# A change to a kernel

A Trainium2 kernel in raw Bass for eight cores. Each change is traced through the code before it is run; then its result is given, and at the end why.

## The inputs

From the reference program:

~~~python
D_MODEL = 1024
BATCH = 8
SEQ = 2048
DEPTH = 1
CHUNK = 128
A_GROUPS = 8
A_GROUP_DIM = D_MODEL // A_GROUPS
A_WIDTH = A_GROUPS * A_GROUP_DIM
B_HEADS = 16
B_HEAD_DIM = D_MODEL // B_HEADS
B_WIDTH = B_HEADS * B_HEAD_DIM
DILATED_PATTERNS = ((128, 1), (512, 4), (2048, 16))
N_BRANCHES = 2
D_FF = 4 * D_MODEL
EPS = 1e-6
IN_SPLITS = (A_WIDTH, 2 * A_WIDTH, 2 * A_WIDTH + B_WIDTH, 2 * A_WIDTH + 2 * B_WIDTH,
             2 * A_WIDTH + 3 * B_WIDTH, 2 * A_WIDTH + 3 * B_WIDTH + D_MODEL)
IN_COLS = 2 * A_WIDTH + 3 * B_WIDTH + N_BRANCHES * D_MODEL
kernel_name = "hybrid_gmlp_dilated_alibi_block"
def setup_inputs(seed: int = 0) -> dict:
    key = jax.random.key(seed)
    ks = jax.random.split(key, 20)
    f32 = jnp.float32
    def nrm(k, shape, scale):
        return jax.random.normal(k, shape, f32) * scale
    def gain(k, n):
        return 1.0 + nrm(k, (DEPTH, n), 0.02)
    return {
        "x": nrm(ks[0], (BATCH, SEQ, D_MODEL), 1.0),
        "norm_mix_pre": gain(ks[1], D_MODEL),
        "w_in": nrm(ks[2], (DEPTH, D_MODEL, IN_COLS), D_MODEL ** -0.5),
        "b_gate": nrm(ks[3], (DEPTH, N_BRANCHES, D_MODEL), 0.02),
        "ln_v_g": gain(ks[4], A_WIDTH),
        "ln_v_b": nrm(ks[5], (DEPTH, A_WIDTH), 0.02),
        "w_s": nrm(ks[6], (DEPTH, A_GROUPS, CHUNK, CHUNK), 0.5 * CHUNK ** -0.5),
        "b_s": 1.0 + nrm(ks[7], (DEPTH, A_GROUPS, CHUNK), 0.02),
        "w_a_proj": nrm(ks[8], (DEPTH, A_WIDTH, D_MODEL), A_WIDTH ** -0.5),
        "w_b_proj": nrm(ks[9], (DEPTH, B_WIDTH, D_MODEL), B_WIDTH ** -0.5),
        "w_out": nrm(ks[10], (DEPTH, D_MODEL, D_MODEL), D_MODEL ** -0.5),
        "norm_mix_post": gain(ks[11], D_MODEL),
        "norm_ffn_pre": gain(ks[12], D_MODEL),
        "w_ff1": nrm(ks[13], (DEPTH, D_MODEL, D_FF), D_MODEL ** -0.5),
        "w_ff2": nrm(ks[14], (DEPTH, D_FF, D_MODEL), D_FF ** -0.5),
        "norm_ffn_post": gain(ks[15], D_MODEL),
    }
~~~

## The kernel

This version passes the check below. Parts that the changes do not touch are left out, as marked.

~~~python
import math
from contextlib import ExitStack
import numpy as np
import ml_dtypes
import concourse.bass as bass
import concourse.mybir as mybir
from concourse.bass_utils import run_bass_kernel_spmd
F32 = mybir.dt.float32
BF16 = mybir.dt.bfloat16
AF = mybir.ActivationFunctionType
ALU = mybir.AluOpType
EPS = 1e-6
SEQ = 2048
DM = 1024
NCORES = 8
NHP = 8
class Key:
    __slots__ = ("name", "ivs", "rows", "lastw", "readers", "over")
    def __init__(self, name, ivs, rows):
        self.name, self.ivs, self.rows = name, ivs, rows
        self.lastw = None
        self.readers = []
        self.over = []
def _overlap(a, b):
    if a.rows[0] >= b.rows[1] or b.rows[0] >= a.rows[1]:
        return False
    i = j = 0
    while i < len(a.ivs) and j < len(b.ivs):
        if a.ivs[i][0] < b.ivs[j][1] and b.ivs[j][0] < a.ivs[i][1]:
            return True
        if a.ivs[i][1] <= b.ivs[j][1]:
            i += 1
        else:
            j += 1
    return False
def _covers(a, b):
    if a.rows[0] > b.rows[0] or a.rows[1] < b.rows[1]:
        return False
    i = 0
    for lo, hi in b.ivs:
        while i < len(a.ivs) and a.ivs[i][1] < hi:
            i += 1
        if i >= len(a.ivs) or a.ivs[i][0] > lo:
            return False
    return True
class Buf:
    def __init__(self, P, name, off, shape, dt):
        self.P, self.name, self.off = P, name, off
        self.shape = list(shape)
        self.es = 4 if dt == F32 else 2
        self.t = P.nc.alloc_sbuf_tensor_at("sb_" + name, [128] + self.shape, dt, offset=P.base + off)
        n = self.es
        for s in shape:
            n *= s
        self.size = n
        assert P.base + off + n <= P.nc.sbuf_usable_end, (name, off, n)
        self.cache = {}
    def __getitem__(self, idx):
        return self.t[idx]
    def key(self, *sel, rows=(0, 128)):
        sel = tuple(sel) + (None,) * (len(self.shape) - len(sel))
        c = (sel, rows)
        k = self.cache.get(c)
        if k is None:
            rng = []
            for s, n in zip(sel, self.shape):
                if s is None:
                    rng.append((0, n))
                elif isinstance(s, int):
                    rng.append((s, s + 1))
                else:
                    rng.append(s)
            strides = [1] * len(self.shape)
            for i in range(len(self.shape) - 2, -1, -1):
                strides[i] = strides[i + 1] * self.shape[i + 1]
            ivs = [(0, 1)]
            for (a, b), st, n in zip(rng, strides, self.shape):
                if (a, b) == (0, n):
                    ivs = [(lo * n, hi * n) for lo, hi in ivs]
                else:
                    ivs = [(x * n + a, x * n + b) for lo, hi in ivs for x in range(lo, hi)]
            merged = []
            for lo, hi in sorted(ivs):
                if merged and merged[-1][1] == lo:
                    merged[-1] = (merged[-1][0], hi)
                else:
                    merged.append((lo, hi))
            k = self.P.mkkey(f"{self.name}{sel}", [(self.off + lo * self.es, self.off + hi * self.es) for lo, hi in merged], rows)
            self.cache[c] = k
        return k
# ... lines 91 to 93 left out
class Plan:
    ENGS = ("pe", "act", "dve", "pool", "sp")
    def __init__(self, nc, es):
        self.nc, self.es = nc, es
        self.base = (nc.sbuf_base + 63) // 64 * 64
        self.ops = []
        self.keys = []
        self.named = {}
        self.chan_last = {}
        self.prio = 0.0
    def mkkey(self, name, ivs, rows=(0, 128)):
        k = Key(name, ivs, rows)
        for o in self.keys:
            if _overlap(k, o):
                k.over.append(o)
                o.over.append(k)
        self.keys.append(k)
        return k
    def nkey(self, name):
        k = self.named.get(name)
        if k is None:
            k = self.named[name] = Key(name, [], (0, 128))
        return k
    def bank(self, b):
        return self.nkey(("bank", b))
    def _add(self, eng, fns, cost, reads, writes, prio, nb=0, chan=None, lat=0.0, name=""):
# ... lines 120 to 122 left out
        o.prio = self.prio if prio is None else prio
        o.preds, o.order, o.succ = set(), set(), []
        isdma = nb > 0
        def need(p, raw):
            if p is None or p is o:
                return
            same = p.eng == eng and p.nb == 0 and not isdma
            if same and eng == "pe":
                o.order.add(p)
            else:
                o.preds.add(p)
# ... lines 134 to 159 left out
    def pe(self, mms, reads, banks, prio=None, name=""):
        cost = 0.0
        fns = []
        for (out, l, r, st, sp, n, slow) in mms:
            cost += max(n / 2400.0 + 0.0025, 0.050) * (0.85 if slow else 1.0)
            fns.append(lambda e, out=out, l=l, r=r, st=st, sp=sp:
                       e.matmul(out, lhsT=l, rhs=r, start=st, stop=sp, skip_group_check=True))
        return self._add("pe", fns, cost, reads, [self.bank(b) for b in banks], prio, lat=0.17, name=name)
    def tr(self, outs_ins, ident, reads, banks, prio=None, name=""):
        fns = [lambda e, a=a, b=b: e.transpose(out=a, in_=b, identity=ident) for a, b in outs_ins]
        return self._add("pe", fns, 0.06 * len(fns), reads, [self.bank(b) for b in banks], prio, lat=0.17, name=name)
    def act(self, fn, n, reads, writes, banks=(), prio=None, name="", acc=False):
        return self._add("act", [fn], (0.45 if acc else 0.23) + n / 1370.0, reads, list(writes) + [self.bank(b) for b in banks], prio, lat=0.02, name=name)
    def dve(self, fn, n, reads, writes, banks=(), prio=None, name="", rate=1):
        return self._add("dve", [fn], 0.1 + n / (870.0 * rate), reads, list(writes) + [self.bank(b) for b in banks], prio,
                         lat=0.04, name=name)
    def pool(self, fn, us, reads, writes, prio=None, name=""):
        return self._add("pool", [fn], us, reads, writes, prio, lat=0.05, name=name)
    def dma(self, q, fns, nbytes, chan, reads, writes, prio=None, name="", after=None, lat=2.0):
        if not isinstance(fns, (list, tuple)):
            fns = [fns]
        cost = (0.45 if q != "pool" else 0.7) * len(fns)
        o = self._add(q, list(fns), cost, reads, writes, prio, nb=nbytes, chan=chan, lat=lat, name=name)
        if after is not None:
            o.preds.add(after)
        return o
    def chain(self, ops):
        for a, b in zip(ops, ops[1:]):
            b.order.add(a)
# ... lines 189 to 252 left out
    def emit(self):
        nc = self.nc
        sems = {e: self.es.enter_context(nc.semaphore("s_" + e)) for e in self.ENGS}
        cnt = {e: 0 for e in self.ENGS}
        ccnt = {}
        for o in self.glob:
            if o.nb:
                c = o.chan
                if c not in sems:
                    sems[c] = self.es.enter_context(nc.semaphore("d_" + str(c)))
# ... lines 263 to 288 left out
        def replay(lst, e):
            for it in lst:
                if it[0] == "w":
                    e.wait_ge(it[1], it[2])
                else:
                    o = it[1]
                    for j, fn in enumerate(o.fns):
                        ins = fn(e)
                        if o.nb:
                            ins.then_inc(it[2], 16)
                        elif j == len(o.fns) - 1:
                            ins.then_inc(it[2], 1)
        with nc.Block() as block:
            @block.tensor
            def _(e):
                replay(lists["pe"], e)
            @block.scalar
            def _(e):
                replay(lists["act"], e)
            @block.vector
            def _(e):
                replay(lists["dve"], e)
            @block.gpsimd
            def _(e):
                replay(lists["pool"], e)
            @block.sync
            def _(e):
                replay(lists["sp"], e)
def build_nc():
    nc = bass.Bass("TRN2", target_bir_lowering=False)
    def din(name, shape, dt=F32):
        return nc.dram_tensor(name, list(shape), dt, kind="ExternalInput").ap()
# ... lines 321 to 336 left out
    out_d = nc.dram_tensor("out", [SEQ, DM], F32, kind="ExternalOutput").ap()
    vscr_d = nc.dram_tensor("v_scr", [4, 4, 128, 4, 384], BF16).ap()
    x1_d = nc.dram_tensor("x1_scr", [16, 128, DM], F32).ap()
    w1b_d = nc.dram_tensor("w1_bf", [16, 128, 2048], BF16).ap()
    w1c_d = nc.dram_tensor("w1_comb", [16, 128, 2048], BF16).ap()
    w2b_d = nc.dram_tensor("w2_bf", [4, 128, 8192], BF16).ap()
    w2c_d = nc.dram_tensor("w2_comb", [4, 128, 8192], BF16).ap()
    es = ExitStack()
    P = Plan(nc, es)
    psall = es.enter_context(nc.psum_tensor("pst", [128, 8, 512], F32))
    def ps(b):
        return psall[:, b, :]
    def psr(b, lo, hi):
        return psall[lo:hi, b, :]
    K = 1024
    def buf(name, off, shape, dt=BF16):
        return Buf(P, name, int(off), shape, dt)
    def toks(ap, i):
        c, a = i // 4, i % 4
        return ap.rearrange("(m r) d -> r m d", r=16)[c + 4 * a]
# ... lines 357 to 366 left out
    QT = [buf(f"QT{i}", (112 + 4 * i) * K, [2048]) for i in range(2)]
    KT = [buf(f"KT{i}", (120 + 4 * i) * K, [2048]) for i in range(2)]
# ... lines 369 to 373 left out
    EB = [buf(f"EB{i}", 160 * K + 2560 * i, [2, 640]) for i in range(2)]
# ... lines 375 to 379 left out
    NX, NXN = 8, 4
# ... lines 381 to 389 left out
    P.prio = -2000.0
# ... lines 391 to 398 left out
    def keep(n):
        return P.pe([(ps(2), warm[:, 0:128], warm[:], True, True, 512, False)] * n, [warm.key()], [2], prio=-3000.0)
    seq, gmm = [keep(6)], []
    for hf in range(2):
        gmm.append(P.pe([(ps(6 + hf), ones1[0:1, :], grow[0:1, 512 * hf:512 * hf + 512], True, True, 2048, False)], [ones1.key(), grow.key()],
                        [6 + hf]))
        P.dve(lambda e, hf=hf: e.tensor_copy(out=gbc[:, 512 * hf:512 * hf + 512], in_=ps(6 + hf)), 512, [],
              [gbc.key((512 * hf, 512 * hf + 512))], [6 + hf])
    def load_wqk(hp, prio, after=None):
        d = hp % 2 if hp < NHP - 1 else 2
        P.dma("pool", lambda e: e.dma_start(out=wqk[d][:].rearrange("p k c -> p (k c)"), in_=wqk_d[hp]), 1e6, f"wqk{d}", [],
              [wqk[d].key()], prio=prio, after=after)
    def load_eb(hp, prio, after=None):
        d = hp % 2
        P.dma("sp", lambda e: e.dma_start(out=EB[d][:].rearrange("p a c -> p (a c)"), in_=eb_d[hp]), 0.33e6, f"eb{d}", [], [EB[d].key()],
              prio=prio, after=after)
    def load_wv(pr, prio, after=None):
        d = pr % 2
        P.dma("pool", lambda e: e.dma_start(out=wvb[d][:].rearrange("p k c -> p (k c)"), in_=wv_d[pr]), 1e6, f"wvb{d}", [],
              [wvb[d].key()], prio=prio, after=after)
    nhalf = buf("nhalf", C0 + 1024, [4], F32)
    P.pool(lambda e: e.memset(nhalf[:], -0.5), 0.3, [], [nhalf.key()], prio=-3000)
    XORD = list(range(16))
# ... lines 422 to 431 left out
        P.pool(lambda e, i=i: e.tensor_scalar(out=stat[:, 16 + i:17 + i], in0=stat[:, i:i + 1], scalar1=1.0 / DM, scalar2=EPS, op0=ALU.mult,
                                              op1=ALU.add), 0.25, [ks], [kr], prio=pr)
        P.pool(lambda e, i=i: e.tensor_tensor(out=stat[:, 16 + i:17 + i], in0=stat[:, 16 + i:17 + i], in1=nhalf[:, 0:1], op=ALU.pow), 0.6,
               [kr, nhalf.key()], [kr], prio=pr)
        P.dve(lambda e, b=b, n=n, i=i: e.scalar_tensor_tensor(out=xn[n % NXN][:], in0=xt[b][:], scalar=stat[:, 16 + i:17 + i], in1=gbc[:],
                                                              op0=ALU.mult, op1=ALU.mult), 1024, [kx, kr, gbc.key()], [kn], prio=pr)
# ... lines 438 to 452 left out
        P.dve(lambda e, i=i: e.memset(stg[i][:, :, :, 64:128], 1.0), 2048, [], [stg[i].key()], prio=-1950 + i)
    T = 100.0
    pctr = [0]
    def pbank():
        pctr[0] += 1
        return 6 + pctr[0] % 2
    k0v = [[P.mkkey(f"KT0_{d}w{w}", [(KT0[d].off + 2 * (128 * b + 32 * w), KT0[d].off + 2 * (128 * b + 32 * w + 32)) for b in range(16)])
            for w in range(4)] for d in range(2)]
    def k0key(d, w):
        return k0v[d][w]
    first = []
    def proj_qk(hp, pos, only=range(8)):
# ... lines 465 to 489 left out
    def proj_v(pr, rng, pos):
        d = pr % 2
        for i2 in rng:
            P.prio = pos(i2)
            bk = pbank()
            mms = []
            for u in range(2):
                i = 2 * i2 + u
                for kc in range(8):
                    mms.append((ps(bk)[:, 256 * u:256 * u + 256], hT[:, kc, 128 * i:128 * i + 128], wvb[d][:, kc, :],
                                kc == 0 and u == 0, kc == 7, 256, False))
            first.append(P.pe(mms, [wvb[d].key(), hTt[2 * i2], hTt[2 * i2 + 1]], [bk]))
            o = stg[d][:, 2 * i2:2 * i2 + 2, :, :].rearrange("p t h (s c) -> p (t h) s c", s=3)[:, :, 0:3:2, :]
            P.dve(lambda e, bk=bk, o=o: e.tensor_copy(out=o, in_=ps(bk).rearrange("p (a s c) -> p a s c", a=4, s=2)), 512, [],
                  [stg[d].key((2 * i2, 2 * i2 + 2))], [bk])
            if i2 % 2 == 1:
                q = i2 // 2
                P.dma("sp", lambda e, q=q: e.dma_start(out=vscr_d[pr, q],
                                                       in_=stg[d][:, 4 * q:4 * q + 4, :, :].rearrange("p t h c -> p t (h c)")),
                      393e3, f"vs{d}_{q}", [stg[d].key((4 * q, 4 * q + 4))], [P.nkey(("vscr", pr, q))])
    def load_v(hp, prio):
        d, pr, hh = hp % 2, hp // 2, hp % 2
        src = vscr_d[pr].rearrange("c m a x -> (c m a) x")[:, 192 * hh:192 * hh + 192]
        rd = [P.nkey(("vscr", pr, q)) for q in range(4)]
        s0 = src.rearrange("(c b q) x -> c q b x", c=4, q=32)
        P.dma("sp", [lambda e, c=c: e.dma_start(out=V0[d][32 * c:32 * c + 32, :, :], in_=s0[c]) for c in range(4)], 786e3, f"v0_{d}", rd,
              [V0[d].key()], prio=prio)
        P.dma("sp", lambda e: e.dma_start(out=V1[d][:], in_=src.rearrange("(b p) x -> p b x", p=128)), 786e3, f"v1_{d}", rd, [V1[d].key()],
              prio=prio + 1)
    NCV = [3, 3, 2, 3, 3, 3, 3, 0]
    conv = []
    for g in range(16):
        conv.append(lambda g=g: P.dma("pool", lambda e: e.dma_start(out=w1b_d[g], in_=w1_d[g]), 1e6, f"cv{g % 2}", [],
                                      [P.nkey(("w1b", g))], after=anchor[0]))
    for h in range(4):
        for q in range(4):
            c = slice(2048 * h, 2048 * h + 2048)
            conv.append(lambda q=q, h=h, c=c: P.dma("pool", lambda e: e.dma_start(out=w2b_d[q][:, c], in_=w2_d[q][:, c]), 1e6, f"cv{q % 2}", [],
                                                    [P.nkey(("w2b", q, h))], after=anchor[0]))
    anchor = [None]
    pctr3 = [0]
    sctr, p0ctr, p12ctr, ectr, lctr = [0], [0], [0], [0], [0]
    def view(buf2, rows):
        return buf2[rows, :].rearrange("p (t m) -> p t m", m=128)
    def s_job(hp, p, blocks, prio):
        d = hp % 2
        P.prio = prio
# ... lines 537 to 539 left out
        for n, blk in enumerate(blocks):
            for hh in range(2):
                rows = slice(64 * hh, 64 * hh + 64)
                kv, qv = view(KT[d], rows), view(QT[d], rows)
                if p == 0:
# ... lines 545 to 547 left out
                    n0, nn = 256 * n, 16 * w
                elif p == 1:
                    c, m = blk
                    kk = KT1[d][rows, 512 * c + 128 * m:512 * c + 128 * m + 128]
# ... lines 552 to 559 left out
        W = n0 + nn
        if p == 2:
            ks = [KT[d].key((512 * (blocks[0] // 4), 512 * (blocks[0] // 4) + 512)), QT[d].key((512 * (blocks[0] // 4), 512 * (blocks[0] // 4) + 512))]
        elif p == 1:
            c = blocks[0][0]
            ks = [KT1[d].key((512 * c, 512 * c + 512)), QT[d].key((512 * c, 512 * c + 512))]
# ... lines 566 to 580 left out
        def mul(o, i0, i1, n):
            P.dve(lambda e: e.tensor_tensor(out=o, in0=i0, in1=i1, op=ALU.mult), n, rk, [pt.key()], rate=2, name="mask")
        if p == 2:
            f = lambda t: t[:, :, :].rearrange("p h (a q) -> p h a q", a=4)
# ... lines 585 to 595 left out
        return pt
    def pv_class(hp, c, p0t, p1t, p2t, prio):
        d, pr, hj = hp % 2, hp // 2, hp % 2
        sd = pr % 2
        bks = (4, 5)
        if hp >= 6:
            r = [(4, 5, 7)[(pctr3[0] + j) % 3] for j in range(2)]
            pctr3[0] += 2
            bks = tuple(r)
        if hp == NHP - 1 and c == 3:
            bks = (0, 1)
        P.prio = prio
        first = [True, True]
        def lhs(V, blk, hh):
            return V[:, blk, 64 * hh:64 * hh + 128]
        def out(hh, a0, an, m0, mn):
            o = ps(bks[hh]).rearrange("p (a m) -> p a m", a=4)
            return o[:, a0:a0 + an, m0:m0 + mn]
        for hs in (((0,), (1,)) if hp >= 6 else ((0, 1),)):
            bk = [bks[hh] for hh in hs]
            for j in range(8):
                mms = []
                for blk in (2 * j, 2 * j + 1):
                    w = 16 if blk < 15 else 8
                    for hh in hs:
                        r = p0t[j][:, hh, 256 * (blk % 2) + 4 * w * c:256 * (blk % 2) + 4 * w * c + 4 * w]
                        mms.append((out(hh, 0, 4, 8 * blk, w), lhs(V0[d], blk, hh), r.rearrange("p (a m) -> p a m", a=4), first[hh], False,
                                    4 * w, False))
                        first[hh] = False
                P.pe(mms, [V0[d].key(), p0t[j].key()], bk, name="pv0")
            for n2 in range(2):
                mms = []
                for m in (2 * n2, 2 * n2 + 1):
                    w = 64 if m < 3 else 32
                    for hh in hs:
                        r = p1t[n2][:, hh, 256 * (m % 2):256 * (m % 2) + 4 * w]
                        mms.append((out(hh, 0, 4, 32 * m, w), lhs(V1[d], 4 * c + m, hh), r.rearrange("p (a m) -> p a m", a=4), False, False,
                                    4 * w, False))
                P.pe(mms, [V1[d].key(), p1t[n2].key()], bk, name="pv1")
            mms = []
            for a in range(4):
                for hh in hs:
                    mms.append((ps(bks[hh])[:, 128 * a:128 * a + 128], stg[sd][:, 4 * c + a, hj, 64 * hh:64 * hh + 128],
                                p2t[:, hh, 128 * a:128 * a + 128], False, a == 3, 128, False))
            anchor[0] = P.pe(mms, [stg[sd].key((4 * c, 4 * c + 4)), p2t.key()], bk, name="pv2")
        P.prio = prio - 20
        lr = Lr[lctr[0] % 2]
        lctr[0] += 1
        for hh in range(2):
            lo = 64 * hh
            P.act(lambda e, hh=hh, lo=lo: e.activation(out=lr[lo:lo + 64, :], in_=psr(bks[hh], 64 - lo, 128 - lo), func=AF.Ln), 512, [],
                  [lr.key(rows=(lo, lo + 64))], [bks[hh]], name="ln")
        P.act(lambda e: e.activation(out=lr[:], in_=lr[:], func=AF.Exp, scale=-1.0), 512, [lr.key()], [lr.key()], name="rexp")
        for hh in range(2):
            lo = 64 * hh
            P.dve(lambda e, hh=hh, lo=lo: e.tensor_tensor(out=ybT[lo:lo + 64, hp, 512 * c:512 * c + 512], in0=psr(bks[hh], lo, lo + 64),
                                                          in1=lr[lo:lo + 64, :], op=ALU.mult), 512, [lr.key()],
                  [ybT.key(hp, (512 * c, 512 * c + 512), rows=(lo, lo + 64))], [bks[hh]], name="norm")
    seq += gmm
    for nm in ("w16 t0 w4 t1 w4 t2 w4 t3 w6 k0 t4 q0 t5 w4 t6 v0 t7 v1 k1 t8 q1 t9 t10 v2 t11 v3 k2 t12 q2 t13 t14 v4 t15 v5 "
               "k3 q3 v6 v7").split():
        n = int(nm[1:])
        if nm[0] == "w":
            seq.append(keep(n))
        elif nm[0] == "t":
            seq.append(trs[n])
        elif nm[0] == "v":
            proj_v(0, [n], lambda i: -1980.0 + 20 * i)
            seq.append(first[-1])
        else:
            proj_qk(0, lambda i, n: -1990.0 + 20 * i, [2 * n + (nm[0] == "q")])
            seq.append(first[-1])
    P.chain(seq)
    load_v(0, -1500.0)
    load_eb(0, -1600.0, gate[9])
    for hp in range(NHP):
        b0 = hp * T
        if hp < NHP - 1:
            load_eb(hp + 1, b0 - 10, anchor[0] or gate[15])
            if hp < NHP - 3:
                load_wqk(hp + 2, b0 + 60)
            elif hp == NHP - 3:
                load_wqk(hp + 2, b0 - 5, anchor[0])
            pv_ = hp // 2 + 1
            if pv_ < 4:
                if hp % 2 == 1 or hp == 0:
                    load_wv(pv_ if hp == 0 else pv_ + 1, b0 + 20, gate[15]) if (hp == 0 or pv_ + 1 < 4) else None
                proj_v(pv_, range(4) if hp % 2 == 0 else range(4, 8), lambda i, b0=b0: b0 - 15 + 15 * (i % 4))
        p0t = [s_job(hp, 0, [2 * j, 2 * j + 1], b0 + j * 5 - 15) for j in range(8)]
        for c in range(4):
            p1t = [s_job(hp, 1, [(c, 2 * n2), (c, 2 * n2 + 1)], b0 + (8 + 3 * c + n2) * 5 - 15) for n2 in range(2)]
            p2t = s_job(hp, 2, [4 * c + a for a in range(4)], b0 + (10 + 3 * c) * 5 - 15)
            pv_class(hp, c, p0t, p1t, p2t, b0 + (11 + 3 * c) * 5)
            if c >= 4 - NCV[hp]:
                P.prio = b0 + (11 + 3 * c) * 5 + 1
                conv.pop(0)()
            if c == 0 and hp < NHP - 1:
                proj_qk(hp + 1, lambda i, n, b0=b0, hp=hp: b0 + (12 if hp < 6 else 7) * i)
                load_v(hp + 1, b0 + (15 if hp % 2 == 0 else 40))
    gc = buf("gc", 64 * K, [16, 1024])
    yaT = buf("yaT", 96 * K, [8, 2048])
    wva = buf("wva", 144 * K, [8, 1024])
    wu = [buf(f"wu{i}", o * K, [8, 128]) for i, o in enumerate((132, 134, 140, 142, 128, 130, 136, 138))]
    Rx = buf("Rx", 160 * K, [8, 512], F32)
    wsTf = buf("wsTf", 176 * K, [1024], F32)
    BS = buf("BS", 180 * K, [1024], F32)
    wsT = buf("wsT", 184 * K, [8, 128])
    maskt = buf("maskt", 186 * K, [128], F32)
    onesf = buf("onesf", 186.5 * K, [128], F32)
    bst = [buf(f"bst{i}", 187 * K + 64 * i, [16], F32) for i in range(4)]
    epsc = buf("epsc", 187.5 * K, [16], F32)
    gv = [buf(f"gv{i}", (188 + 4 * i) * K, [1024], F32) for i in range(2)]
    hTc = [buf(f"hTc{i}", o * K, [8, 128]) for i, o in enumerate((64, 66, 68, 70, 92, 104, 160, 198, 200, 202))]
    tmpm = [buf(f"tmpm{i}", (196 + i) * K, [512]) for i in range(2)]
    M0 = 800.0
    P.prio = M0 - 100
    for q in range(4):
        P.dma("pool", lambda e, q=q: e.dma_start(out=wva[:, 2 * q:2 * q + 2, :].rearrange("p k c -> p (k c)"), in_=wva_d[q]), 1e6, f"wva{q}",
              [], [wva.key((2 * q, 2 * q + 2))], prio=M0 - 180 + q)
    P.dma("sp", lambda e: e.dma_start(out=wsTf[:], in_=wsT_d[:, :]), 0.5e6, "c3", [], [wsTf.key()])
    P.dma("sp", lambda e: e.dma_start(out=maskt[:], in_=mask_d[:, :]), 64e3, "c4", [], [maskt.key()])
    P.dma("sp", lambda e: e.dma_start(out=BS[:], in_=bs_d[0:1, :].partition_broadcast(128)), 0.5e6, "c5", [], [BS.key()])
    P.prio = M0 - 10
    P.dve(lambda e: e.tensor_scalar(out=small[:, bg_c:bg_c + 16], in0=small[:, bg_c:bg_c + 16], scalar1=0.5, scalar2=1.0, op0=ALU.mult,
                                    op1=ALU.mult), 16, [ksm], [ksm])
    P.pool(lambda e: e.memset(epsc[:], -0.5), 0.3, [], [epsc.key()])
    P.pool(lambda e: e.memset(onesf[:], 1.0), 0.3, [], [onesf.key()])
    NRAW = 7
    raw = [buf(f"raw{i}", o * K, [1024], F32) for i, o in enumerate((112, 120, 128, 136, 88, 100, 72))]
    lastexp = [o for o in P.ops if o.name == "rexp"][-1]
    def vbanks(n):
        if n < NRAW:
            return (6, 6)
        return {NRAW: (2, 3)}.get(n, (6, 7))
    def gslot(n):
        return (n + 6) % 16
    for n in range(16):
        P.prio = M0 + 4 * n
        hc = hTc[n if n < 7 else 7 + (n - 7) % 3]
        P.pool(lambda e, n=n, hc=hc: e.tensor_copy(out=hc[:].rearrange("p k (t m) -> p k t m", t=16),
                                                   in_=hT[:].rearrange("p k (t m) -> p k t m", t=16)[:, :, :, 8 * n:8 * n + 8]), 1.3,
               [hT.key()], [hc.key()], prio=M0 + 4 * n - (150 if n < 7 else 10))
        bb = vbanks(n)
        g_, b_ = gv[n % 2], bst[n % 4]
        for hf in range(2):
            P.pe([(ps(bb[hf]), hc[:, kc, :], wva[:, kc, 512 * hf:512 * hf + 512], kc == 0, kc == 7, 512, False) for kc in range(8)],
                 [hc.key(), wva.key()], [bb[hf]], name="va")
            if n < NRAW:
                r_ = raw[n]
                rk = r_.key((512 * hf, 512 * hf + 512))
                P.dve(lambda e, hf=hf, bb=bb, r_=r_: e.tensor_copy(out=r_[:, 512 * hf:512 * hf + 512], in_=ps(bb[hf])), 512, [], [rk], [bb[hf]])
                gl = P.act(lambda e, hf=hf, r_=r_, g_=g_: e.activation(out=g_[:, 512 * hf:512 * hf + 512], in_=r_[:, 512 * hf:512 * hf + 512],
                                                                      func=AF.Gelu_apprx_tanh), 512, [rk],
                           [g_.key((512 * hf, 512 * hf + 512))], name="gelu")
            else:
                gl = P.act(lambda e, hf=hf, bb=bb, g_=g_: e.activation(out=g_[:, 512 * hf:512 * hf + 512], in_=ps(bb[hf]),
                                                                      func=AF.Gelu_apprx_tanh), 512, [],
                           [g_.key((512 * hf, 512 * hf + 512))], [bb[hf]], name="gelu")
            gl.preds.add(lastexp)
            if n < NRAW:
                gl.prio = M0 + 40 + n
            P.dve(lambda e, hf=hf, g_=g_, b_=b_: e.bn_stats(out=b_[:, 6 * hf:6 * hf + 6], in_=g_[:, 512 * hf:512 * hf + 512]), 512,
                  [g_.key((512 * hf, 512 * hf + 512))], [b_.key((6 * hf, 6 * hf + 6))])
        P.dve(lambda e, b_=b_: e.bn_aggr(out=b_[:, 12:14], in_=b_[:, 0:12]), 12, [b_.key((0, 12))], [b_.key((12, 14))])
        P.pool(lambda e, b_=b_: e.tensor_scalar(out=b_[:, 14:15], in0=b_[:, 13:14], scalar1=1.0, scalar2=EPS, op0=ALU.mult, op1=ALU.add),
               0.3, [b_.key((12, 14))], [b_.key((14, 15))])
        P.pool(lambda e, b_=b_: e.tensor_tensor(out=b_[:, 15:16], in0=b_[:, 14:15], in1=epsc[:, 0:1], op=ALU.pow), 0.8,
               [b_.key((14, 15)), epsc.key()], [b_.key((15, 16))])
        P.dve(lambda e, b_=b_: e.scalar_tensor_tensor(out=b_[:, 14:15], in0=b_[:, 12:13], scalar=-1.0, in1=b_[:, 15:16], op0=ALU.mult,
                                                      op1=ALU.mult), 1, [b_.key((12, 16))], [b_.key((14, 15))])
        P.act(lambda e, n=n, g_=g_, b_=b_: e.activation(out=gc[:, gslot(n), :], in_=g_[:], func=AF.Identity, scale=b_[:, 15:16],
                                                        bias=b_[:, 14:15]), 1024, [g_.key(), b_.key((14, 16))], [gc.key(gslot(n))])
    P.prio = M0 + 20
    P.dve(lambda e: e.tensor_tensor(out=wsTf[:].rearrange("p (g t) -> p g t", g=8), in0=wsTf[:].rearrange("p (g t) -> p g t", g=8),
                                    in1=maskt[:].unsqueeze(1).broadcast_to([128, 8, 128]), op=ALU.mult), 1024, [wsTf.key(), maskt.key()],
          [wsTf.key()])
    P.dve(lambda e: e.tensor_copy(out=wsT[:].rearrange("p g t -> p (g t)"), in_=wsTf[:]), 1024, [wsTf.key()], [wsT.key()])
    for hf in range(2):
        P.pe([(ps(4 + hf), onesf[:], wsTf[:, 512 * hf:512 * hf + 512], True, True, 2048, False)], [onesf.key(), wsTf.key()], [4 + hf])
        for gi in range(4):
            g = 4 * hf + gi
            P.dve(lambda e, g=g, gi=gi, hf=hf: e.scalar_tensor_tensor(
                out=BS[:, 128 * g:128 * g + 128], in0=ps(4 + hf)[:, 128 * gi:128 * gi + 128], scalar=small[:, lb_c + g:lb_c + g + 1],
                in1=BS[:, 128 * g:128 * g + 128], op0=ALU.mult, op1=ALU.add), 128, [ksm, BS.key()], [BS.key((128 * g, 128 * g + 128))], [4 + hf],
                prio=M0 + 2)
    for g in range(8):
        o = Rx[:, g, :].rearrange("p (t b m) -> p t b m", t=16, b=4)
        P.dve(lambda e, g=g, o=o: e.tensor_copy(
            out=o, in_=BS[:, 128 * g:128 * g + 128].rearrange("p (t m) -> p t m", t=16).unsqueeze(2).broadcast_to([128, 16, 4, 8])), 512,
            [BS.key((128 * g, 128 * g + 128))], [Rx.key(g)], prio=M0 + 70 + g)
# ... lines 786 to 791 left out
    for g in range(8):
        for w in range(4):
# ... lines 794 to 798 left out
            P.act(lambda e, bk=bk, g=g, w=w: e.activation(out=yaT[:, g, 512 * w:512 * w + 512], in_=ps(bk), func=AF.Gelu_apprx_tanh), 512, [],
                  [yaT.key(g, (512 * w, 512 * w + 512))], [bk])
        anchor[0] = P.ops[-1]
        P.prio = U0 + 10 * g + 4
        conv.pop(0)()
        for n4 in range(4):
# ... lines 805 to 811 left out
            P.dve(lambda e, bk=bk, g=g, tm=tm: e.scalar_tensor_tensor(out=tm[:], in0=ps(bk), scalar=small[:, lg_c + g:lg_c + g + 1],
                                                                      in1=Rx[:, g, :], op0=ALU.mult, op1=ALU.add), 512,
                  [ksm, Rx.key(g)], [tm.key()], [bk])
            y = yv[:, g, :, 32 * n4:32 * n4 + 32]
            P.dve(lambda e, y=y, tm=tm: e.tensor_tensor(out=y, in0=y, in1=tm[:].rearrange("p (t q) -> p t q", t=16), op=ALU.mult), 512,
                  [tm.key(), yaT.key(g)], [yaT.key(g)], rate=2)
    merged = buf("merged", 64 * K, [8, 2048])
# ... lines 819 to 822 left out
    PB = [buf(f"PB{i}", (160 + 8 * i) * K, [8, 512]) for i in range(4)]
# ... lines 824 to 846 left out
    for cb in range(8):
# ... lines 848 to 854 left out
        for w in range(4):
# ... lines 856 to 860 left out
            for j in (0, 1, 3, 2):
# ... lines 862 to 867 left out
                P.pe([(pj, wb[:, j, kc, :], srcs[j][:, kc, 512 * w:512 * w + 512], kc == 0, kc == 7, 512, False) for kc in range(8)],
                     [wb.key(), sk[j]], [bkj[j]], name="g" + str(j))
                s_, m = sg[it % 2], mA[it % 2 if cb < 7 else 0]
                if j < 2:
                    P.act(lambda e, j=j, cb=cb, pj=pj, s_=s_: e.activation(out=s_[j][:], in_=pj, func=AF.Tanh, scale=0.5,
                                                                           bias=small[:, bg_c + 8 * j + cb:bg_c + 8 * j + cb + 1]), 512, [ksm],
                          [s_[j].key()], [bkj[j]], name="tanh")
                elif j == 3:
                    P.dve(lambda e, pj=pj, s_=s_: e.scalar_tensor_tensor(out=s_[1][:], in0=s_[1][:], scalar=1.0, in1=pj, op0=ALU.add,
                                                                         op1=ALU.mult), 512, [s_[1].key()], [s_[1].key()], [bkj[j]])
                else:
                    P.dve(lambda e, pj=pj, s_=s_, m=m: e.scalar_tensor_tensor(out=m[:], in0=s_[0][:], scalar=1.0, in1=pj, op0=ALU.add,
                                                                              op1=ALU.mult), 512, [s_[0].key()], [m.key()], [bkj[j]])
                    anchor[0] = P.ops[-1]
            P.dve(lambda e, cb=cb, w=w, s_=s_, m=m: e.tensor_tensor(out=merged[:, cb, 512 * w:512 * w + 512], in0=m[:], in1=s_[1][:],
                                                                    op=ALU.add), 512, [m.key(), s_[1].key()],
                  [merged.key(cb, (512 * w, 512 * w + 512))])
            prep(it, G0 + 20 * cb + 5 * w - (6 if it else 0), anchor[0])
        if conv:
            P.prio = G0 + 20 * cb + 12
# ... lines 888 to 890 left out
    xn3 = [buf(f"xn3_{i}", o * K, [1024]) for i, o in enumerate((202, 44))]
    gpost = buf("gpost", 184 * K, [1024], F32)
    gpre = buf("gpre", 188 * K, [1024], F32)
    junk3 = buf("junk3", 204 * K, [512])
    NEARLY = 4
# ... lines 896 to 898 left out
    F0 = 1200.0
    P.dma("sp", lambda e: e.dma_start(out=gpost[:], in_=gains_d[1:2, :].partition_broadcast(128)), 512e3, "gpo", [], [gpost.key()],
          prio=F0 - 5)
    P.dma("sp", lambda e: e.dma_start(out=gpre[:], in_=gains_d[2:3, :].partition_broadcast(128)), 512e3, "gpr", [], [gpre.key()],
          prio=F0 - 4)
    h2T = merged
    fgate = {}
    for i in range(16):
        P.prio = F0 + 4 * i if i >= NEARLY else G0 + 140 + 5 * (i + 1) - 2
        early = i < NEARLY
        s_, x_ = st[i % 4], xo[xslot[i]]
        junk5, junk6 = junks[0 if early else 1]
        bb = (0, 1) if i == 6 else ((4, 5), (6, 7))[(i + (i > 6)) % 2]
        kx = x_.key()
        P.dma("sp", lambda e, i=i, x_=x_: e.dma_start(out=x_[:], in_=toks(x_d, i)), 512e3, f"xo{xslot[i]}", [], [kx], prio=P.prio - 8 if not early else G0 + 120 + i)
        km = [merged.key(None, (128 * i, 128 * i + 128))]
        for hf in range(2):
            P.pe([(ps(bb[hf]), merged[:, kc, 128 * i:128 * i + 128], wout[:, kc, 512 * hf:512 * hf + 512], kc == 0, kc == 7, 512, False)
                  for kc in range(8)], km + [wout.key()], [bb[hf]], name="oproj")
            fgate[i] = P.ops[-1]
        pp = psall[:, bb[0]:bb[0] + 2, :].rearrange("p b c -> p (b c)")
        n_, t_ = xn3[0 if early else i % 2], tp[i % 2]
        rstd = lambda src, dst, eps, s_=s_: (
            P.pool(lambda e: e.tensor_scalar(out=s_[:, dst:dst + 1], in0=s_[:, src:src + 1], scalar1=1.0 / DM, scalar2=eps, op0=ALU.mult,
                                             op1=ALU.add), 0.25, [s_.key((src, src + 1))], [s_.key((dst, dst + 1))]),
            P.pool(lambda e: e.tensor_tensor(out=s_[:, dst:dst + 1], in0=s_[:, dst:dst + 1], in1=nhalf[:, 0:1], op=ALU.pow), 0.6,
                   [s_.key((dst, dst + 1)), nhalf.key()], [s_.key((dst, dst + 1))]))
        P.act(lambda e, pp=pp, s_=s_, junk5=junk5: e.activation(out=junk5[:], in_=pp, func=AF.Square, accum_out=s_[:, 0:1]), 1024, [],
              [junk5.key(), s_.key((0, 1))], bb, acc=True)
        rstd(0, 4, 4 * EPS)
        if early:
            P.dve(lambda e, pp=pp, s_=s_: e.scalar_tensor_tensor(out=pp, in0=pp, scalar=s_[:, 4:5], in1=gpost[:], op0=ALU.mult,
                                                                 op1=ALU.mult), 1024, [s_.key((4, 5)), gpost.key()], [], bb)
            P.dve(lambda e, x_=x_, pp=pp: e.tensor_tensor(out=x_[:], in0=pp, in1=x_[:], op=ALU.add), 1024, [kx], [kx], bb)
        else:
            P.dve(lambda e, pp=pp, s_=s_, t_=t_: e.scalar_tensor_tensor(out=t_[:], in0=pp, scalar=s_[:, 4:5], in1=gpost[:], op0=ALU.mult,
                                                                        op1=ALU.mult), 1024, [s_.key((4, 5)), gpost.key()], [t_.key()], bb)
            P.dve(lambda e, x_=x_, t_=t_: e.tensor_tensor(out=x_[:], in0=t_[:], in1=x_[:], op=ALU.add), 1024, [kx, t_.key()], [kx])
        P.dma("sp", lambda e, i=i, x_=x_: e.dma_start(out=x1_d[i], in_=x_[:]), 512e3, f"x1s{xslot[i]}", [kx], [P.nkey(("x1", i))])
        P.act(lambda e, x_=x_, s_=s_, junk6=junk6: e.activation(out=junk6[:], in_=x_[:], func=AF.Square, accum_out=s_[:, 5:6]), 1024, [kx],
              [junk6.key(), s_.key((5, 6))], acc=True)
        rstd(5, 7, EPS)
        P.dve(lambda e, x_=x_, s_=s_, n_=n_: e.scalar_tensor_tensor(out=n_[:], in0=x_[:], scalar=s_[:, 7:8], in1=gpre[:], op0=ALU.mult,
                                                                    op1=ALU.mult), 1024, [kx, s_.key((7, 8)), gpre.key()], [n_.key()])
        bk = 3 if i <= NEARLY else 2 + i % 2
        pbf = ps(bk).bitcast(BF16)
        P.tr([(pbf[:, 128 * kc:128 * kc + 128], n_[:, 128 * kc:128 * kc + 128]) for kc in range(8)], ident[:], [n_.key(), kid], [bk])
        kh = h2T.key(None, (128 * i, 128 * i + 128))
        P.act(lambda e, i=i, pbf=pbf: e.activation(out=h2T[:, :, 128 * i:128 * i + 128], in_=pbf.rearrange("p (k t) -> p k t", k=8),
                                                   func=AF.Copy), 1024, [], [kh], [bk])
    hid = buf("hid", 0, [16, 2, 1024])
    TB = buf("TB", 96 * K, [3, 4, 512])
    S1 = buf("S1", 108 * K, [16, 512])
    gfin = buf("gfin", 124 * K, [1024], F32)
    NRING = 5
    RO = [152, 160, 168, 192, 184]
    r1 = [buf(f"r1_{i}", o * K, [7, 4, 128]) for i, o in enumerate(RO)]
    r2 = [buf(f"r2_{i}", o * K, [8, 512]) for i, o in enumerate(RO)]
    SNO = [144, 146, 148, 150, 128, 130, 132, 134, 136, 138, 140, 142]
    sn = [buf(f"sn{i}", o * K, [512], F32) for i, o in enumerate(SNO)]
    sne = [buf(f"sne{i}", (108 + 2 * i) * K, [512], F32) for i in range(8)]
    NMIX = 6
    xb = [buf(f"xi{i}", (176 + 4 * i) * K, [2, 512], F32) for i in range(2)]
    hx = buf("hx", 64 * K, [8, 2, 512], F32)
    xis = [(f"xh{s}_{j}", (lambda a, s=s, j=j: hx[:, 2 * j + a, s, :]), hx[:, 2 * j:2 * j + 2, s, :], hx.key((2 * j, 2 * j + 2), s),
            [hx.key(2 * j + a, s) for a in range(2)]) for s in range(2) for j in range(4)]
    xis += [(f"xb{j}", (lambda a, j=j: xb[j][:, a, :]), xb[j][:], xb[j].key(), [xb[j].key(a) for a in range(2)]) for j in range(2)]
# ... lines 966 to 968 left out
    P.dma("sp", lambda e: e.dma_start(out=gfin[:], in_=gains_d[3:4, :].partition_broadcast(128)), 512e3, "gfi", [], [gfin.key()], prio=L0 - 10)
    P.dve(lambda e: e.tensor_scalar(out=gfin[:], in0=gfin[:], scalar1=math.sqrt(DM), scalar2=0.0, op0=ALU.mult, op1=ALU.add), 1024, [gfin.key()],
          [gfin.key()], prio=L0 - 4, rate=2)
    ring = [0]
    bset = [0]
    def rslot():
        i = ring[0] % NRING if ring[0] >= NMIX else ring[0] % 4
        ring[0] += 1
        return i
    for s in range(2):
        LS = L0 + 300 * s
        t0 = 1024 * s
        n1, n2 = slice(t0, t0 + 512), slice(t0 + 512, t0 + 1024)
        k1, k2 = (t0, t0 + 512), (t0 + 512, t0 + 1024)
        lo, hi = (0, 4), (4, 8)
        def tt(o, i0, i1, op, rk, wk, prio, n=2048):
            P.dve(lambda e: e.tensor_tensor(out=o, in0=i0, in1=i1, op=op), n, rk, [wk], prio=prio, rate=2, name="comb")
        p = LS - 5 if s else F0 + 4 * 7 + 1.5
        tt(TB[:, 0], h2T[:, 0:4, n2], h2T[:, 0:4, n1], ALU.subtract, [h2T.key(lo, k1), h2T.key(lo, k2)], TB.key(0), p)
        tt(TB[:, 1], h2T[:, 4:8, n2], TB[:, 0], ALU.subtract, [h2T.key(hi, k2), TB.key(0)], TB.key(1), p)
        tt(h2T[:, 0:4, n2], h2T[:, 4:8, n2], h2T[:, 0:4, n2], ALU.subtract, [h2T.key(hi, k2), h2T.key(lo, k2)], h2T.key(lo, k2), p)
        tt(TB[:, 2], h2T[:, 4:8, n1], TB[:, 1], ALU.subtract, [h2T.key(hi, k1), TB.key(1)], TB.key(2), p)
        rhs = {"B11": (lambda kc: h2T[:, kc, n1], h2T.key(lo, k1)), "B21": (lambda kc: h2T[:, 4 + kc, n1], h2T.key(hi, k1)),
               "B22": (lambda kc: h2T[:, 4 + kc, n2], h2T.key(hi, k2)), "T1": (lambda kc: TB[:, 0, kc, :], TB.key(0)),
               "T2": (lambda kc: TB[:, 1, kc, :], TB.key(1)), "T3": (lambda kc: h2T[:, kc, n2], h2T.key(lo, k2)),
               "T4": (lambda kc: TB[:, 2, kc, :], TB.key(2))}
        for g in range(16):
# ... lines 996 to 1008 left out
            def mmp(j, m, r, bk, st, wt=wt, g0=g0, gd=gd):
                f, kr = rhs[r]
                P.prio = g0 + gd * j
                P.pe([(ps(bk), wt[:, m, kc, :], f(kc), st and kc == 0, kc == 3, 512, False) for kc in range(4)], [wt.key(m), kr], [bk], name="ff1")
                P.prio -= 2.0
            def snap(o, bk):
                P.act(lambda e: e.activation(out=o[:], in_=ps(bk), func=AF.Copy), 512, [], [o.key()], [bk], name="snap")
            def evict(h, nn, a, bk):
                P.dve(lambda e, g=g: e.tensor_tensor(out=hid[:, g, h, 512 * nn:512 * nn + 512], in0=ps(bk), in1=a[:], op=ALU.add), 512, [a.key()],
                      [hid.key(g, h, (512 * nn, 512 * nn + 512))], [bk])
            def relu(h, c0, c1):
                P.dve(lambda e, g=g: e.tensor_scalar(out=hid[:, g, h, c0:c1], in0=hid[:, g, h, c0:c1], scalar1=0.0, scalar2=0.0, op0=ALU.max,
                                                     op1=ALU.max), c1 - c0, [hid.key(g, h, (c0, c1))], [hid.key(g, h, (c0, c1))], rate=4)
            def square(h, c0, c1):
                P.dve(lambda e, g=g: e.tensor_tensor(out=hid[:, g, h, c0:c1], in0=hid[:, g, h, c0:c1], in1=hid[:, g, h, c0:c1], op=ALU.mult),
                      c1 - c0, [hid.key(g, h, (c0, c1))], [hid.key(g, h, (c0, c1))], rate=2)
            mmp(0, 0, "B11", ba, True)
# ... lines 1026 to 1053 left out
        A = {"A11": lambda g, c: hid[:, g, 0, c], "A12": lambda g, c: hid[:, g, 1, c], "A22": lambda g, c: hid[:, g, 1, 512 + c.start:512 + c.stop],
             "S3": lambda g, c: hid[:, g, 0, 512 + c.start:512 + c.stop], "S": lambda g, c: S1[:, g, c]}
        def akey(nm, gk, p):
            c, d = (128 * p, 128 * p + 128), (512 + 128 * p, 640 + 128 * p)
            return {"A11": lambda: hid.key(gk, 0, c), "A12": lambda: hid.key(gk, 1, c), "A22": lambda: hid.key(gk, 1, d),
                    "S3": lambda: hid.key(gk, 0, d), "S": lambda: S1.key(gk, c)}[nm]()
        s1, u2, u3 = sn[0:4], sn[4:8], sn[8:12]
        st_ = {}
        for o, (nm, src, q, bank0, start) in enumerate((("A11", "b", 1, 0, True), ("A12", "b", 2, 4, True), ("S", "c", 0, 4, True),
# ... lines 1063 to 1065 left out
            for h in range(2):
                rs = rslot()
                wt = r2[rs]
                sl.append(wt)
                hc = slice(4096 * h, 4096 * h + 4096)
                srcd = w2b_d if src == "b" else w2c_d
                rk = [P.nkey(("w2b", q, 2 * h + i)) for i in range(2)] if src == "b" else [P.nkey(("w2c", 8 * h + i)) for i in range(8)]
                P.dma("sp", lambda e, wt=wt, srcd=srcd, q=q, hc=hc: e.dma_start(out=wt[:].rearrange("p g c -> p (g c)"), in_=srcd[q][:, hc]), 1.05e6,
                      f"rg{rs}a", rk, [wt.key()], prio=F2 + 16 * o + 8 * h - 60)
            order = [(h, p) for h in range(2) for p in range(4)] if o < 5 + (s == 0) else [(h, p) for p in range(4) for h in range(2)]
            for h, p in order:
# ... lines 1077 to 1092 left out
                def snp(d, bk=bk):
                    P.act(lambda e: e.activation(out=d[:], in_=ps(bk), func=AF.Copy), 512, [], [d.key()], [bk], name="snap")
                def acc(d, bk):
                    P.dve(lambda e: e.tensor_tensor(out=d[:], in0=ps(bk), in1=d[:], op=ALU.add), 512, [d.key()], [d.key()], [bk])
                def sq(src, col, rk, bks, sp_=sp_):
                    P.act(lambda e: e.activation(out=junk4[:], in_=src, func=AF.Square, accum_out=sp_[:, col:col + 1]), 512, rk,
                          [junk4.key(), sp_.key((col, col + 1))], bks, acc=True)
                def fin(i, halves, c0, sp_=sp_):
# ... lines 1101 to 1109 left out
                    for hf, (src, k, bks) in enumerate(halves):
                        hs = slice(512 * hf, 512 * hf + 512)
                        P.dve(lambda e, src=src, hf=hf, xh=xh: e.scalar_tensor_tensor(out=xh(hf), in0=src, scalar=sp_[:, c0 + 3:c0 + 4], in1=xh(hf),
                                                                                      op0=ALU.mult, op1=ALU.add), 512, [rk, kh[hf]] + k, [kh[hf]], bks)
                        if s:
                            P.dma(oq, lambda e, i=i, xh=xh, hf=hf, hs=hs: e.dma_start(out=toks(out_d, i)[:, hs], in_=xh(hf)), 256e3, xc + f"s{hf}",
# ... lines 1116 to 1119 left out
                def gain(src, hf, k, bks=()):
                    P.dve(lambda e: e.tensor_tensor(out=src, in0=src, in1=gfin[:, 512 * hf:512 * hf + 512], op=ALU.mult), 512, k + [gfin.key()], k, bks)
                if o == 0:
                    snp(s1[p])
# ... lines 1124 to 1148 left out
_CACHE = {}
def _tokens():
    t, m = np.meshgrid(np.arange(16), np.arange(128), indexing="ij")
    return 16 * m + (t // 4) + 4 * (t % 4)
# ... lines 1153 to 1180 left out
def kernel(x, norm_mix_pre, w_in, b_gate, ln_v_g, ln_v_b, w_s, b_s, w_a_proj, w_b_proj, w_out,
# ... lines 1182 to 1187 left out
    U, VA, Q, KK, VB, GA, GB = [win[:, 1024 * j:1024 * j + 1024] for j in range(7)]
    def pk(w):
        return w.reshape(8, 128, w.shape[1]).transpose(1, 0, 2)
# ... lines 1191 to 1222 left out
~~~

## The check

Each version is built for the chip and then run in the instruction-level simulator with its race detector on. The run must end, and the outputs must be finite and agree with the reference within bounds. A version can fail by a data race, a semaphore race, a deadlock, NaN or inf, wrong values, a read of memory that it has not written, or a refusal by the build. The simulator fills memory that was never written with NaN and refuses most reads of bytes that still belong to an earlier tile. The race detector takes semaphore waits and drains, with what follows from them, as order. Queue order serves between TensorE's matmuls and transposes, except in the row-tile case below; on another engine it does not order a compute instruction's write after an earlier compute instruction's read, whatever the distance. It also counts as data races, when nothing orders them, two engines on one PSUM bank and 32-partition quadrant, reads included; two matmuls from different row tiles of one tiling mode into one bank and quadrant; and two Pool instructions in which different Q7 cores both read or both write the same 16 partitions, the cores being counted from each operand's start partition. A wait on an engine's compute instruction covers its earlier compute instructions. Most reads of SBUF or PSUM bytes last written under another tensor's name are refused, padding included.

## Change 1, to the kernel above

~~~diff
--- before.py
+++ after.py
@@ -674,8 +674,8 @@
             load_eb(hp + 1, b0 - 10, anchor[0] or gate[15])
             if hp < NHP - 3:
                 load_wqk(hp + 2, b0 + 60)
-            elif hp == NHP - 3:
-                load_wqk(hp + 2, b0 - 5, anchor[0])
+            if hp == NHP - 4:
+                load_wqk(hp + 3, b0 - 5, anchor[0])
             pv_ = hp // 2 + 1
             if pv_ < 4:
                 if hp % 2 == 1 or hp == 0:
@@ -683,8 +683,8 @@
                 proj_v(pv_, range(4) if hp % 2 == 0 else range(4, 8), lambda i, b0=b0: b0 - 15 + 15 * (i % 4))
         p0t = [s_job(hp, 0, [2 * j, 2 * j + 1], b0 + j * 5 - 15) for j in range(8)]
         for c in range(4):
-            p1t = [s_job(hp, 1, [(c, 2 * n2), (c, 2 * n2 + 1)], b0 + (8 + 3 * c + n2) * 5 - 15) for n2 in range(2)]
-            p2t = s_job(hp, 2, [4 * c + a for a in range(4)], b0 + (10 + 3 * c) * 5 - 15)
+            p1t = [s_job(hp, 1, [(c, 2 * n2), (c, 2 * n2 + 1)], b0 + (8 + 3 * c + n2) * 5 - (15 if hp < 6 else 25)) for n2 in range(2)]
+            p2t = s_job(hp, 2, [4 * c + a for a in range(4)], b0 + (10 + 3 * c) * 5 - (15 if hp < 6 else 25))
             pv_class(hp, c, p0t, p1t, p2t, b0 + (11 + 3 * c) * 5)
             if c >= 4 - NCV[hp]:
                 P.prio = b0 + (11 + 3 * c) * 5 + 1
@@ -720,7 +720,7 @@
                                     op1=ALU.mult), 16, [ksm], [ksm])
     P.pool(lambda e: e.memset(epsc[:], -0.5), 0.3, [], [epsc.key()])
     P.pool(lambda e: e.memset(onesf[:], 1.0), 0.3, [], [onesf.key()])
-    NRAW = 7
+    NRAW = 6
     raw = [buf(f"raw{i}", o * K, [1024], F32) for i, o in enumerate((112, 120, 128, 136, 88, 100, 72))]
     lastexp = [o for o in P.ops if o.name == "rexp"][-1]
     def vbanks(n):
@@ -731,7 +731,7 @@
         return (n + 6) % 16
     for n in range(16):
         P.prio = M0 + 4 * n
-        hc = hTc[n if n < 7 else 7 + (n - 7) % 3]
+        hc = hTc[n if n < 6 else 6 + (n - 6) % 4]
         P.pool(lambda e, n=n, hc=hc: e.tensor_copy(out=hc[:].rearrange("p k (t m) -> p k t m", t=16),
                                                    in_=hT[:].rearrange("p k (t m) -> p k t m", t=16)[:, :, :, 8 * n:8 * n + 8]), 1.3,
                [hT.key()], [hc.key()], prio=M0 + 4 * n - (150 if n < 7 else 10))
@@ -932,7 +932,7 @@
             P.dve(lambda e, x_=x_, pp=pp: e.tensor_tensor(out=x_[:], in0=pp, in1=x_[:], op=ALU.add), 1024, [kx], [kx], bb)
         else:
             P.dve(lambda e, pp=pp, s_=s_, t_=t_: e.scalar_tensor_tensor(out=t_[:], in0=pp, scalar=s_[:, 4:5], in1=gpost[:], op0=ALU.mult,
-                                                                        op1=ALU.mult), 1024, [s_.key((4, 5)), gpost.key()], [t_.key()], bb)
+                                                                        op1=ALU.mult), 1024, [s_.key((4, 5)), gpost.key()], [t_.key()], bb, prio=P.prio - 5)
             P.dve(lambda e, x_=x_, t_=t_: e.tensor_tensor(out=x_[:], in0=t_[:], in1=x_[:], op=ALU.add), 1024, [kx, t_.key()], [kx])
         P.dma("sp", lambda e, i=i, x_=x_: e.dma_start(out=x1_d[i], in_=x_[:]), 512e3, f"x1s{xslot[i]}", [kx], [P.nkey(("x1", i))])
         P.act(lambda e, x_=x_, s_=s_, junk6=junk6: e.activation(out=junk6[:], in_=x_[:], func=AF.Square, accum_out=s_[:, 5:6]), 1024, [kx],
~~~

### Trace

1. The diff, hunk by hunk.
 - Hunk 1: the hp = 7 QK-weight load moves from iteration hp = 5 to hp = 4. It touches `wqk[2]`, channel `wqk2` and the Pool queue.
 - Hunk 2: the branch 1 and branch 2 `s_job` priorities become 10 lower for hp 6 and 7.
 - Hunk 3: `NRAW` goes from 7 to 6, which changes `vbanks` and `raw`.
 - Hunk 4: the `hTc` slot rule changes to `n if n < 6 else 6 + (n - 6) % 4`.
 - Hunk 5: one DVE `scalar_tensor_tensor` gets `prio=P.prio - 5`.

2. Hunk 1, which loads run. For hp 0 to 4, `hp < NHP - 3` gives loads 2, 3, 4, 5, 6. At hp = 4, `hp == NHP - 4` also gives load 7. At hp = 5 there is none. Every head pair from 2 to 7 is loaded exactly once, and load 7 still precedes `proj_qk(7)`, which is recorded in iteration hp = 6. `anchor[0]` at hp = 4 is the last "pv2" of hp = 3, so it is not None.

3. Is `wqk[2]` free at that earlier point? Its offset is left out, so it may share bytes with another buffer. Sharing hurts only if a buffer's content is read in program order after the new load point but was not read after the old one; earlier readers become predecessors through `mkkey`, which links overlapping keys. Candidates follow.
 - `wvb[1]` holds pair 3 (loaded at hp = 3) and is read by `proj_v(3, range(4, 8))` at hp = 5, after the old load point. It therefore cannot overlap `wqk[2]` in code that passes.
 - `wvb[0]` holds pair 2, last read by `proj_v(2, range(4, 8))` at hp = 3, before the new point.
 - `stg[0]` is read by `pv_class` at hp = 5, and `stg[1]` at hp 6 and 7, both after the old point.
 - `wqk[0]` receives load 6 at hp = 4, read by `proj_qk(6)` at hp = 5, again after the old point.
 - `QT`, `KT`, `V0`, `V1` and `EB` are double buffered by hp % 2, and both slots are still used at hp 5 and 6.
 - `wqk[1]` holds the hp = 5 weights, read by `proj_qk(5)` at hp = 4, c = 0. This is the only listed buffer whose last read lies between the two points. An overlap there would make the separate index 2 pointless, since slot 1 is already free by the old point.
 The declaration of `wqk` is unseen, so this rests on that inference. No printed line shows a clash.

4. Hunk 1, channel and queue. Channel `wqk2` carries this one load in either version, so its semaphore counts 16 once. Load 6 uses `wqk0`. The two loads do not share a semaphore, so neither one's engine increments can meet the other's wait. The Trainium skill's DMA page warns about exactly that sharing. The destination is written by one DMA and read by `proj_qk(7)`, whose weight key is in a left-out line that this diff leaves alone.

5. Hunk 2, numbers. For hp = 6, b0 = 600. The branch 0 jobs keep priorities 585 to 620. Branch 1, c = 0, n2 = 0 moves from 625 to 615, below the p0 job j = 7 at 620. Could a lower number let the later job take a bank or `pt` slot first? Ring counters such as `sctr`, `p0ctr` and `p12ctr` are Python state, and calls keep their order. PSUM writers pass `self.bank(b)` as a write key, and `need` turns earlier accessors into `preds` or, PE to PE, into `order`. Priority enters neither, so j = 7 stays ahead wherever the two share a bank.

6. Hunk 2, accumulation. In `pv_class` at hp ≥ 6 the banks come from (4, 5, 7), while `pbank` gives 6 or 7. With every PE op keyed on its bank, the start matmul of one group cannot slide between another group's matmuls in bank 7, whatever the priorities. That matters because a first matmul clears written bits over the whole bank and quadrants, as the skill's PSUM page states. The scheduler body is left out; priorities out of program order already occur (`prio=M0 + 4 * n - 150`, `gl.prio = M0 + 40 + n`).

7. Hunk 3, paths. n = 0 to 5: `vbanks` gives (6, 6), with a DVE copy into `raw[n]`, then Gelu from SBUF. n = 6: `{6: (2, 3)}`, Gelu straight from PSUM, with `[bb[hf]]` as its bank key. n = 7 to 15: (6, 7). `raw[6]` at 72K is declared but never written or read, so it gets no key.
 Banks 2 and 3 may still belong to hp = 7 scores when n = 6 is scheduled. The va matmul carries bank keys, so it waits for their last recorded reader. At n = 7, bank 6 was last read by the DVE copy for n = 5, whose bank key orders the new matmul.

8. Does the direct Gelu at n = 6 clash in SBUF? `g_` is `gv[0]`, last used by n = 4. The `gelu` write key overlaps the n = 4 `bn_stats` and Identity reads, so it waits. `gl.prio` is no longer deferred for n = 6, so it is M0 + 24 against M0 + 44 for n = 4. The dependency through `gv[0]` still holds it behind n = 4; a cycle would need n = 4 to depend on n = 6, and no key does that. `gl.preds.add(lastexp)` remains.
 The output goes to `gslot(6)` = 12, bytes 88K to 90K, under `raw[4]` (88K to 92K). The gc key overlaps `raw[4]`, read by the n = 4 Gelu, so that write waits too.

9. Hunk 4, slots for n = 0 to 15: 0, 1, 2, 3, 4, 5, 6, 7, 8, 9, 6, 7, 8, 9, 6, 7. Slot 6 is at 160K and now serves n = 6, 10 and 14. Its former single use at n = 6 was followed by `Rx`, whose row g = 0 is 160K to 162K. Could `Rx[0]` be written before n = 14 has read its hTc? The `Rx` copies are recorded after the whole n loop, so `Rx.key(0)` picks up the va matmuls of n = 14 as earlier readers.
 In the other direction, n = 10 rewrites slot 6 after the n = 6 matmuls, by the same key. `EB[0]` (160K, 2560 bytes) is older in program order and was already under slot 6. Slots 7 to 9 span 198K to 204K, clear of `gv` (188K to 196K) and `tmpm` (196K to 198K).

10. The other hTc bytes against gc: slots 0 to 3 at 64K to 72K are gc slots 0 to 3, written by n = 10 to 13 after their reads. Slot 4 at 92K is gc slot 14, written by n = 8. Slot 5 at 104K is clear of `raw[5]` (100K to 104K). The copy's priority test still says `n < 7`, so n = 6 is copied early into slot 6, exactly as before.

11. Hunk 5. `dve` accepts `prio`, and `P.prio` is a number evaluated at the call. Reads `s_.key((4, 5))` and `gpost`, write `t_` and banks `bb` are unchanged. The op cannot precede the Pool `pow` that writes column 4, nor the ACT Square reading `bb`, since both are recorded earlier on shared keys.

12. Weighing. Every hunk moves timing or slot choice, and each new overlap is covered by a byte or bank key. The riskiest new access is the earlier write to `wqk[2]`; the next is slot 6 under `Rx`, closed by `Rx.key(g)` recorded after the loop. The residue is the unseen offset of `wqk[2]` and the unseen scheduler. The forecast is that the version passes.

Verdict before the run: it passes the check (chance of passing: 88 in 100).

### Result

The version passed the check.

## Why change 1 passed

A near version read memory that it had not written, or went out of bounds:

~~~text
RuntimeError: Attempt to read data for sbuf tensor sb_wqk2_64 (id: 27) accessed memory that's uninitialized
~~~

From that version to this one:

~~~diff
--- before.py
+++ after.py
@@ -675,5 +675,5 @@
             if hp < NHP - 3:
                 load_wqk(hp + 2, b0 + 60)
-            elif hp == NHP - 4:
+            if hp == NHP - 4:
                 load_wqk(hp + 3, b0 - 5, anchor[0])
             pv_ = hp // 2 + 1
~~~

The place where this could most easily have broken is the weight load for head pair 7. With `NHP = 8`, the trip hp = 4 satisfies both `hp < NHP - 3` and `hp == NHP - 4`. Because the second test is its own `if`, that trip issues `load_wqk(6, ...)` and then `load_wqk(7, b0 - 5, anchor[0])`. Inside `load_wqk`, `d = hp % 2 if hp < NHP - 1 else 2` sends pair 7 alone to slot 2, so no other pair-2-to-6 load fills it. The load is recorded before `proj_qk(hp + 1, ...)` for hp = 6, and the write key `wqk[d].key()` is there for it to wait on.

The near version had `elif hp == NHP - 4`. At hp = 4 the first branch is already taken, and on every other trip the equality is false, so that load was never issued. Its message names `sb_wqk2_64` as read while uninitialized, which ties directly to this one line. The message does not print the reader; the projection for head pair 7 is likely.

The rule comes from the code and the check: bytes never written may as a rule not be read as a matmul's weights.

Two of the other risks close by keys. The matmuls for n = 6 into banks 2 and 3 carry those bank keys, and the `Rx` copies are recorded after the last use of `hTc` slot 6.

On a chip. No chip run of this version is shown, and a pass in the simulator leaves that open.

The trace in hindsight. No step's conclusion proved false here. Step 6 misstates one detail: at hp = 7, c = 3 the line `bks = (0, 1)` replaces the banks drawn from (4, 5, 7), but those matmuls carry their bank keys too, so its argument holds. Step 2 decided it: it ran hp = 0 to 4, saw that hp = 4 issues both load 6 and load 7, and counted pairs 2 to 7 once each; the near version fails exactly there. The trace ranked the byte range of `wqk[2]` as the riskier matter.

Step 3 rested on an inference, since the declaration of `wqk` is left out; the pass shows that the checker met no fault from the earlier write, though not the offset itself. Steps 5 and 6 leaned on the left-out scheduler; the run settles that this schedule has no deadlock and no bank fault in the simulator. The recounted numbers hold: 615 against 620, slot 12 at 88K, slot 6 for n = 6, 10 and 14.

To carry over. When a load moves to another loop trip inside an `if`/`elif` chain, evaluate each condition for that trip and check that an earlier branch does not already take it; then count that every buffer read later is loaded.
